# Four-layer hybrid attention network ending in a top-two mixture of experts

A Trainium2 kernel in Tile, and a series of changes to it. Each change is traced through the code, then its result is given.

The kernel carries 256 tokens of width 1024 through two attention layers and a second block that ends in an eight-expert feed-forward, `moe`. Most fp32 operands are split into `hi` and `lo` float32r parts by ScalarE and VectorE, and three TensorE products per weight tile accumulate in PSUM tiles tagged `mm`, `at` or `ov`. In `moe`, `gather` packs the rows of one expert with a selection matrix `Pe`, seven groups of 512 hidden columns feed `down`, and `scatter` returns a closure `add` that spreads the result back over `r`; it is held in `late` and run during the next expert, the last one after the loop. A conditional block, `moe_rest`, serves experts with more than 128 rows, after which `put` normalizes and stores `r`. Tile adds all the semaphores here, and each tag's slots are reused once every read and write of the earlier tile is done.

## The inputs

The reference program's inputs, by name, type and shape:

~~~text
x: float32 [1, 256, 1024]
p: float32 [2, 1, 256, 256]
positions: int32 [1, 256]
attn_norm: float32 [2, 1024]
w_in: float32 [2, 1024, 8004]
a_q_norm: float32 [2, 64]
a_k_norm: float32 [2, 64]
a_lambda: float32 [2, 4, 64]
a_subln: float32 [2, 128]
c_q_norm: float32 [2, 64]
c_k_norm: float32 [2, 64]
idx_k_norm: float32 [2, 64]
w_br_a: float32 [2, 512, 1024]
w_br_b: float32 [2, 512, 1024]
w_br_c: float32 [2, 512, 1024]
w_out: float32 [2, 1024, 1024]
mlp_norm: float32 [2, 1024]
w_up: float32 [2, 1024, 4096]
w_down: float32 [2, 4096, 1024]
ple_norm: float32 [2, 1024]
w_ple_gate: float32 [2, 1024, 1024]
w_ple_proj: float32 [2, 256, 1024]
ln_in_g_2: float32 [1024]
ln_in_b_2: float32 [1024]
w_in_2: float32 [2, 1024, 11776]
ret_w_out_2: float32 [2, 1024, 1024]
hgrn_lower_bounds_2: float32 [2, 1024]
hgrn_norm_g_2: float32 [2, 128]
hgrn_w_out_2: float32 [2, 1024, 1024]
swa_sinks_2: float32 [2, 16]
swa_w_out_2: float32 [2, 1024, 1024]
w_o_2: float32 [2, 1024, 1024]
ln_mix_g_2: float32 [2, 1024]
ln_mix_b_2: float32 [2, 1024]
ffn_w_gate_2: float32 [1, 1024, 2816]
ffn_w_up_2: float32 [1, 1024, 2816]
ffn_w_down_2: float32 [1, 2816, 1024]
moe_router_2: float32 [1, 1024, 8]
moe_w_gate_2: float32 [1, 8, 1024, 3584]
moe_w_up_2: float32 [1, 8, 1024, 3584]
moe_w_down_2: float32 [1, 8, 3584, 1024]
ln_ffn_g_2: float32 [2, 1024]
ln_ffn_b_2: float32 [2, 1024]
~~~

## The kernel

This version passes the check below. Parts that the changes do not touch are left out, as marked.

~~~python
import math
from contextlib import contextmanager
import ml_dtypes
import numpy as np
import concourse.bass as bass
import concourse.tile as tile
from concourse import mybir
from concourse._compat import with_exitstack
F32 = mybir.dt.float32
F32R = mybir.dt.float32r
BF16 = mybir.dt.bfloat16
I32 = mybir.dt.int32
ACT = mybir.ActivationFunctionType
ALU = mybir.AluOpType
AX = mybir.AxisListType
S = 256
D = 1024
KU = 2
NEG = -1.0e30
OUT = -3.0e38
EPS = 1e-6
LN_EPS = 1e-5
ALPHA = 4.0 ** 0.25
MAGIC = 12582912.0
# ... lines 25 to 77 left out
    cols["smask16"] = sm.reshape(128, 128)
    cols["zero16"] = np.zeros((128, 512), f)
    groups = {
        "c0": ("ident",),
        "c1": ("ntri", "none", "inv"),
        "c2": ("cen", "hmask", "indg", "decay", "rotc", "rots"),
        "c3": ("slot", "elt"),
        "h0": ("ident16", "cmask16", "smask16", "zero16"),
        "h3": ("stri16", "one16"),
    }
    off, arrays = {}, {}
    for g, keys in groups.items():
        n, parts = 0, []
        for key in keys:
            a = np.asarray(cols[key], dtype=ml_dtypes.bfloat16 if g[0] == "h" else f)
            off[key] = (g, n, a.shape[1])
            parts.append(a)
            n += a.shape[1]
        arrays[g] = np.ascontiguousarray(np.concatenate(parts, axis=1))
    return off, arrays
class Ker:
    COMMON = {"raw": 5, "whi": 5, "wlo": 5, "x": 2, "aT": 6, "row": 2}
    BLOCK1 = {"s4": 14, "s2": 8}
    BLOCK2 = {"s4": 14, "s2": 8}
    MOE = {"s4": 6, "s2": 4, "raw2": 9, "hp": 6, "s1": 4}
    PSUM = {"mm": 3, "tp": 2, "at": 2, "ov": 1}
    def __init__(self, ctx, tc, I, off):
        self.tc, self.nc, self.I, self.off = tc, tc.nc, I, off
        p = lambda name, **k: ctx.enter_context(tc.tile_pool(name=name, bufs=1, **k))
        self.constp = p("constp")
        self.commonp = p("commonp")
        self.smallp = ctx.enter_context(tc.tile_pool(name="smallp", bufs=8))
        self.psump = p("psump", space=bass.MemoryType.PSUM)
        self.phasep, self.bufs = None, dict(self.COMMON)
        self.c = {}
        self.rawtags, self.nraw = ("raw",), 0
        self.behind, self.powed = None, None
        self.pending = []
    @contextmanager
    def phase(self, name, bufs):
        with self.tc.tile_pool(name=name, bufs=1) as p:
            self.phasep, self.bufs = p, {**self.COMMON, **bufs}
            yield p
        self.phasep = None
    def tl(self, tag, shape, dt=F32, name=None):
        pool = self.commonp if tag in self.COMMON else self.phasep
        return pool.tile(shape, dt, tag=tag, name=name or tag, bufs=self.bufs[tag])
    def s4(self, shape, dt=F32, name="s4"):
        return self.tl("s4", shape, dt, name)
    def s2(self, shape, dt=F32, name="s2"):
        return self.tl("s2", shape, dt, name)
    def x2d(self, name):
        return self.tl("x", [128, 2, D], name=name)
    def ps(self, tag):
        return self.psump.tile([128, 512], F32, tag=tag, name="ps_" + tag, bufs=self.PSUM[tag])
    def small(self, shape, dt=F32, name="sm"):
        return self.smallp.tile(shape, dt, tag="sm%d" % (int(np.prod(shape[1:])) // 33), name=name)
    def consts(self, g, pool, eng):
        a = self.I[g]
        t = pool.tile([128, a.shape[1]], BF16 if g[0] == "h" else F32, name="cst_" + g)
        eng.dma_start(t, a)
        for k, (gg, o, m) in self.off.items():
            if gg == g:
                self.c[k] = t[:, o:o + m]
    def setup(self):
        self.consts("c0", self.constp, self.nc.sync)
        self.consts("h0", self.constp, self.nc.gpsimd)
        self.ident = self.c["ident"]
        self.mhalf = self.constp.tile([128, 16], F32, name="mhalf")
        self.nc.gpsimd.memset(self.mhalf, -0.5)
        self.ident16 = self.c["ident16"]
        self.cmask16 = self.c["cmask16"].rearrange("p (t k) -> p t k", t=2)
    def rep(self, ap1d, name):
        t = self.tl("row", [128, D], name=name)
        self.nc.gpsimd.dma_start(t, ap1d.partition_broadcast(128))
        return t
    def later(self, steps, fn):
        self.pending.append([steps, fn])
    def tick(self, steps=1):
        for p in list(self.pending):
            p[0] -= steps
            if p[0] <= 0:
                self.pending.remove(p)
                p[1]()
    def flush(self):
        while self.pending:
            self.tick(100)
    @staticmethod
    def run(gen):
        while True:
            try:
                next(gen)
            except StopIteration as e:
                return e.value
    @staticmethod
    def need(R, *keys):
        while any(k not in R for k in keys):
            yield "blocked"
    def weave(self, R, main, fill):
        def step():
            return next(fill, "end")
        for ask in main:
            if isinstance(ask, str):
                while ask not in R:
                    assert step() not in ("blocked", "end"), ask
            else:
                for _ in range(ask or 0):
                    if step() in ("blocked", "end"):
                        break
# ... lines 187 to 192 left out
    def order(self, first, then):
        self.tc.add_manual_dep(then.ins, first.ins.name, mybir.DependencyInfo(
            mybir.DependencyClass.NoSync, mybir.DependencyReason.DATA), reason="order")
    def log_tables(self, before, after):
        load = self.nc.scalar.preload_act_table_set("natural_log_exp_and_others")
        self.order(before, load)
        self.order(load, after())
    def rsqrt(self, ss, n, scale, eps):
# ... lines 201 to 204 left out
        if n <= 2:
            self.powed = nc.gpsimd.tensor_tensor(y, v, self.mhalf[:, 0:n], op=ALU.pow)
            return y
        i1 = self.small([128, n], I32, name="ri")
# ... lines 209 to 216 left out
    def split(self, hi, lo, src, scale=None):
        nc = self.nc
        if scale is None:
            nc.scalar.copy(hi, src)
            nc.vector.tensor_sub(lo, src, hi.bitcast(F32))
        else:
            nc.scalar.activation(hi, src, ACT.Copy, scale=scale)
            nc.vector.scalar_tensor_tensor(lo, src, scale, hi.bitcast(F32), op0=ALU.mult, op1=ALU.subtract)
    def tsplit(self, hi, lo, src, kt, scale=None):
        nc = self.nc
        p = self.ps("tp")
        for k in range(kt):
            nc.tensor.transpose(p[:, k * 128:(k + 1) * 128], src[:, k * 128:(k + 1) * 128], self.ident)
        self.split(hi, lo, p[:, 0:kt * 128].rearrange("p (k t) -> p k t", k=kt), scale)
    def y_parts(self, y, name, scale=None):
        hi = self.s4([128, 4, 256], F32R, name=name + "h")
        lo = self.s4([128, 4, 256], F32R, name=name + "l")
        for t in range(2):
            tt = slice(t * 128, (t + 1) * 128)
            self.tsplit(hi[:, :, tt], lo[:, :, tt], y[:, t], 4, scale)
        return hi, lo
    def parts_get(self, parts):
        def get(k, t):
            hi, lo = parts[k // 4]
            tt = slice(t * 128, (t + 1) * 128)
            return hi[:, k % 4, tt], lo[:, k % 4, tt]
        return get
    def wload(self, w, k0, kn, c0, n):
        nc = self.nc
        raw = self.tl(self.rawtags[self.nraw % len(self.rawtags)], [128, KU, 512], name="raw")
        self.nraw += 1
        hi = self.tl("whi", [128, KU, 512], F32R)
# ... lines 249 to 253 left out
        sub = nc.vector.tensor_sub(lo[:, 0:kn, 0:n], raw[:, 0:kn, 0:n], hi[:, 0:kn, 0:n].bitcast(F32))
        if self.behind is not None:
            self.order(self.behind, sub)
        return hi, lo
    def wrow(self, w, k):
        nc = self.nc
        raw = self.tl(self.rawtags[self.nraw % len(self.rawtags)], [128, 2, 512], name="raw")
        self.nraw += 1
        hi = self.tl("whi", [128, 2, 512], F32R)
        lo = self.tl("wlo", [128, 2, 512], F32R)
        nc.sync.dma_start(raw.rearrange("p a n -> p (a n)"), w[k * 128:(k + 1) * 128, :])
        nc.scalar.copy(hi, raw)
        nc.vector.tensor_sub(lo, raw, hi.bitcast(F32))
        return hi, lo
    def down(self, aT, w, ks, k_all, acc, ts=(0, 1), hold=False, evac=None):
        def products(k, hl, i, t):
            hi, lo = hl
            for cb in range(2):
                self.mm3(acc[i][cb], aT(k, t), hi[:, cb], lo[:, cb], k == 0, k == k_all - 1)
        held = []
        for k in ks:
            hl = self.wrow(w, k)
            if hold:
                held.append((k, hl))
                continue
            for i, t in enumerate(ts):
                products(k, hl, i, t)
            yield
        for i, t in enumerate(ts):
            for k, hl in held:
                products(k, hl, i, t)
            if evac is not None:
                for cb in range(2):
                    evac(t, cb, acc[i][cb])
    def dense_T(self, aT, w, kt, c0, n, tag):
        nc = self.nc
        ps = [self.ps(tag) for _ in range((n + 255) // 256)]
        for k0 in range(0, kt, KU):
            hi, lo = self.wload(w, k0, KU, c0, n)
            for k in range(k0, k0 + KU):
                ah, al = aT(k)
                for j in range(n // 128):
# ... lines 296 to 298 left out
                    nc.tensor.matmul(o, hi[:, k - k0, cj], ah, start=False, stop=False)
                    nc.tensor.matmul(o, hi[:, k - k0, cj], al, start=False, stop=(k == kt - 1 and (j % 2 == 1 or j == n // 128 - 1)))
            self.tick()
            yield
        return ps
    def mm3(self, out, a, whi, wlo, start, stop):
        nc = self.nc
        ah, al = a
        nc.tensor.matmul(out, ah, wlo, start=start, stop=False)
        nc.tensor.matmul(out, ah, whi, start=False, stop=False)
        nc.tensor.matmul(out, al, whi, start=False, stop=stop)
    def dense(self, aT, w, kt, c0, n, tag="mm", ts=(0, 1), ps=None, k_from=0, k_all=None, hold=0, evac=None):
        if ps is None:
            ps = [self.ps(tag) for _ in ts]
        last = (k_all or kt) - 1
        loads = list(range(0, kt, KU))
        held = []
# ... lines 316 to 327 left out
        for i, t in enumerate(ts):
            for j, kk in enumerate(held):
                for k, h, l in kk:
                    self.mm3(ps[i][:, 0:n], aT(k, t), h, l, k == 0, k == last)
                if j % 2:
                    self.tick()
                    yield
            if evac is not None:
                evac(t, ps[i])
        return ps
    def feeder(self, scale=None):
        parts = {}
        def put(t, c, src):
            if c not in parts:
                parts[c] = [self.tl("aT", [128, 4, 256], F32R, name="aT" + n) for n in "hl"]
            tt = slice(t * 128, (t + 1) * 128)
            hi, lo = parts[c]
            self.tsplit(hi[:, :, tt], lo[:, :, tt], src, 4, scale)
        def get(k, t=None):
            tt = slice(0, 256) if t is None else slice(t * 128, (t + 1) * 128)
            return tuple(p[:, k % 4, tt] for p in parts[k // 4])
        return put, get
    def rms_feeder(self, x, gain_ap):
        nc = self.nc
        gain = self.rep(gain_ap, "gain")
        feed, get = self.feeder()
        ss = self.small([128, 2, 2], name="xss")
        def put(t, c):
            cc = slice(c * 512, (c + 1) * 512)
            g = self.s2([128, 512], name="xg")
            nc.vector.tensor_mul(g, x[:, t, cc], gain[:, cc])
            feed(t, c, g)
            sq = self.s2([128, 512], name="xsq")
            nc.scalar.activation(sq, x[:, t, cc], ACT.Square, accum_out=ss[:, t, c:c + 1])
        def rstd():
            s = self.small([128, 2], name="xs")
            nc.vector.tensor_add(s, ss[:, :, 0], ss[:, :, 1])
            return self.rsqrt(s, 2, 1.0 / D, EPS)
        return put, get, rstd
    def ln_feeder(self, r, gname, bname, idx, done):
        nc, I = self.nc, self.I
        ga, ba = (I[gname], I[bname]) if idx is None else (I[gname][idx], I[bname][idx])
        g, b = self.rep(ga, "lng"), self.rep(ba, "lnb")
        st = self.small([128, 2, 2, 6], name="bst")
        seen = [0, 0]
        def put(t, c):
            cc = slice(c * 512, (c + 1) * 512)
            nc.vector.bn_stats(st[:, t, c], r[:, t, cc])
            seen[t] += 1
            if seen[t] < 2:
                return
            mv = self.small([128, 2], name="mv")
            nc.vector.bn_aggr(mv, st[:, t].rearrange("p a b -> p (a b)"))
            rs = self.rsqrt(mv[:, 1:2], 1, 1.0, LN_EPS)
            for c in range(2):
                cc = slice(c * 512, (c + 1) * 512)
                nc.vector.scalar_tensor_tensor(r[:, t, cc], r[:, t, cc], mv[:, 0:1], g[:, cc], op0=ALU.subtract, op1=ALU.mult)
                nc.vector.scalar_tensor_tensor(r[:, t, cc], r[:, t, cc], rs, b[:, cc], op0=ALU.mult, op1=ALU.add)
                done(t, c)
        return put
    def rope_tables(self, pool):
        nc, I = self.nc, self.I
        pi = self.small([128, 2], I32, name="pi")
        nc.gpsimd.dma_start(pi, I["positions"].rearrange("b (t p) -> p (b t)", p=128), allow_slow_non_contiguous=True)
        pf = self.small([128, 2], name="pf")
        nc.vector.tensor_copy(pf, pi)
        ang = pool.tile([128, 2, 32], F32, name="ang")
# ... lines 395 to 397 left out
        for nm, add, post in (("sin", 0.0, 0.0), ("cos", 0.25, math.pi / 2)):
# ... lines 399 to 409 left out
            o = pool.tile([128, 2, 32], F32, name="rope_" + nm)
            nc.scalar.activation(o, r, ACT.Sin)
            self.rope[nm] = o
        ns = pool.tile([128, 2, 32], F32, name="rope_ns")
        nc.vector.tensor_scalar(ns, self.rope["sin"], -1.0, None, op0=ALU.mult)
        self.rope["nsin"] = ns
    def rope_prep(self, i):
        nc, I = self.nc, self.I
        g = self.phasep.tile([128, 5, 64], F32, tag="rgain", name="rgain")
        for j, nm in enumerate(("a_q_norm", "a_k_norm", "c_q_norm", "c_k_norm", "idx_k_norm")):
            nc.gpsimd.dma_start(g[:, j, :], I[nm][i].partition_broadcast(128))
        tab = self.phasep.tile([128, 6, 2, 2, 64], F32, tag="rtab", name="rtab")
        cos, sin, nsin = self.rope["cos"], self.rope["sin"], self.rope["nsin"]
        for j in (5, 4, 2, 3, 0, 1):
            for hf in range(2):
# ... lines 425 to 427 left out
                if j == 5:
                    nc.gpsimd.tensor_copy(tab[:, 5, :, 0, d], cos)
                    nc.gpsimd.tensor_copy(tab[:, 5, :, 1, d], sn)
                else:
                    nc.gpsimd.tensor_tensor(tab[:, j, :, 0, d], cos, g[:, j, d].unsqueeze(1).to_broadcast([128, 2, 32]), op=ALU.mult)
                    nc.gpsimd.tensor_tensor(tab[:, j, :, 1, d], sn, g[:, j, o].unsqueeze(1).to_broadcast([128, 2, 32]), op=ALU.mult)
        return tab
    def rotate(self, out, w, tab, j, t, nh):
        nc = self.nc
        ct = tab[:, j, t, 0, :].unsqueeze(1).to_broadcast([128, nh, 64])
        st = tab[:, j, t, 1, :]
        m2 = self.s2([128, nh, 64], name="rm2")
        for hf in range(2):
            d = slice(32 * hf, 32 * hf + 32)
            o = slice(32 - 32 * hf, 64 - 32 * hf)
            nc.gpsimd.tensor_tensor(m2[:, :, d], w[:, :, o], st[:, d].unsqueeze(1).to_broadcast([128, nh, 32]), op=ALU.mult)
        nc.vector.tensor_mul(out, w, ct)
        nc.vector.tensor_add(out, out, m2)
    def head_rs(self, u, nh):
        nc = self.nc
        ss = self.small([128, 2 * nh], name="hss")
        for t in range(2):
            sq = self.s2([128, nh, 64], name="hsq")
            nc.scalar.activation(sq, u[:, t], ACT.Square)
            nc.vector.tensor_reduce(ss[:, t * nh:(t + 1) * nh], sq, axis=AX.X, op=ALU.add)
        return self.rsqrt(ss, 2 * nh, 1.0 / 64, EPS)
    def qk(self, R, key, aT, w, c0, rstd, tab, j, scale, hold=0):
        nc = self.nc
        ps = yield from self.dense(aT, w, 8, c0, 512, hold=hold)
# ... lines 457 to 467 left out
        def post():
            qT = self.s4([128, 4, 256], name=key + "T")
            for t in range(2):
                p = self.ps("tp")
                vf = v[:, t].rearrange("p h d -> p (h d)")
                for k in range(4):
                    nc.tensor.transpose(p[:, k * 128:(k + 1) * 128], vf[:, k * 128:(k + 1) * 128], self.ident)
                nc.scalar.activation(qT[:, :, t * 128:(t + 1) * 128], p.rearrange("p (k t) -> p k t", k=4), ACT.Copy, scale=scale)
            R[key] = qT
        self.later(1 if tab is None else 6, post)
    def vproj(self, aT, w, c0, rstd):
        nc = self.nc
        ps = yield from self.dense(aT, w, 8, c0, 512)
        v = self.s4([128, 2, 512], name="vv")
        for t in range(2):
            nc.scalar.activation(v[:, t], ps[t], ACT.Copy, scale=rstd[:, t:t + 1])
        return v
    def softmax_quad(self, t, ops, bias, nsink=None):
# ... lines 486 to 497 left out
        P = []
# ... lines 499 to 507 left out
    def chunk_bias(self, t):
        c0 = 128 * t + 64
        return (lambda z: z[:, :, c0:c0 + 64]), self.cmask16[:, 0, 64:128].unsqueeze(1).to_broadcast([128, 2, 64])
# ... lines 511 to 522 left out
    def pipeline(first, second, n, gaps):
        first(0)
        yield gaps[0]
        for i in range(n):
            if i + 1 < n:
                first(i + 1)
            yield gaps[1]
            second(i)
            yield gaps[2]
    def branch_b(self, qT, kT, v):
# ... lines 533 to 538 left out
        def strict(a):
            for d0, d1 in diag:
                nc.gpsimd.affine_select(a[:, :, d0:d1], a[:, :, d0:d1], [[0, 2], [1, 128]], ALU.is_ge, 0.0, base=-1, channel_multiplier=-1)
# ... lines 542 to 595 left out
        return [(hi, lo)]
    def index_proj(self, R, aT, w, rstd, tab):
        nc = self.nc
        ps = yield from self.dense(aT, w, 8, 4608, 324)
# ... lines 600 to 648 left out
    def branch_c(self, qT, kT, v, sel):
# ... lines 650 to 663 left out
        def values(i):
# ... lines 665 to 667 left out
            P = held.pop(i)
# ... lines 669 to 681 left out
    def lambdas(self, pool):
# ... lines 683 to 691 left out
        self.nlam = pool.tile([128, 2], F32, name="nlam")
# ... lines 693 to 696 left out
    def branch_a(self, qT, kT, v, i, gsub):
# ... lines 698 to 717 left out
        def values(j):
# ... lines 719 to 721 left out
            P = held.pop(j)
# ... lines 723 to 740 left out
    def gate(self, aT, w, c0, scale):
        nc = self.nc
        out = []
        for cb in range(2):
            ps = yield from self.dense(aT, w, 8, c0 + cb * 512, 512)
            g = self.s4([128, 2, 512], name="g")
            for t in range(2):
                nc.scalar.activation(g[:, t], ps[t], ACT.Tanh, scale=scale[t])
            out.append(g)
        return out
# ... lines 751 to 754 left out
            def evac(t, p):
                if first:
                    nc.vector.scalar_tensor_tensor(m[:, t, c], gates[cb][:, t], 1.0, p, op0=ALU.add, op1=ALU.mult)
                else:
                    tmp = self.s2([128, 512], name="mt")
                    nc.vector.scalar_tensor_tensor(tmp, gates[cb][:, t], 1.0, p, op0=ALU.add, op1=ALU.mult)
                    nc.vector.tensor_add(m[:, t, c], m[:, t, c], tmp)
                if put is not None:
                    put(t, cb, m[:, t, c])
            yield from self.dense(y, w, kt, cb * 512, 512, hold=4 if put is not None and cb else 0, evac=evac)
    def layer1(self, i, x, feed, nxt):
# ... lines 766 to 769 left out
        R = {}
        def rstd():
            R["rstd"] = rstd_of()
            R["hrs"] = self.small([128, 2], name="hrs")
            nc.vector.tensor_scalar(R["hrs"], R["rstd"], 0.5, None, op0=ALU.mult)
            return R["rstd"]
# ... lines 776 to 780 left out
        gsub = self.phasep.tile([128, 128], F32, tag="gsub", name="gsub")
# ... lines 782 to 786 left out
        def main():
            R["yb"] = self.parts_get((yield from self.branch_b(R["bq"], R["bk"], bv)))
            yield "cv"
            yield "ck"
            R["yc"] = self.parts_get((yield from self.branch_c(R["cq"], R["ck"], R["cv"], R["sel"])))
            yield "av"
            yield "ak"
            R["ya"] = self.parts_get((yield from self.branch_a(R["aq"], R["ak"], R["av"], i, gsub)))
# ... lines 795 to 814 left out
        x1 = self.x2d("x1")
        put, hT, rstd_m = self.rms_feeder(x1, I["mlp_norm"][i])
        for cb in range(2):
            c = slice(cb * 512, (cb + 1) * 512)
            def evac(t, p):
                nc.vector.tensor_add(x1[:, t, c], x[:, t, c], p)
                put(t, cb)
            run(self.dense(mT, I["w_out"][i], 8, cb * 512, 512, hold=4, evac=evac))
        x2 = self.x2d("x2")
        put, pT, rstd_p = self.rms_feeder(x2, I["ple_norm"][i])
        self.mlp(i, x1, hT, rstd_m, x2, put)
        return self.ple(i, x2, pT, rstd_p, nxt)
    def mlp(self, i, x, aT, rstd, x2, put):
        nc, I = self.nc, self.I
        r2 = self.small([128, 2], name="r2")
        acc = [[self.ps("mm" if (t, cb) != (1, 1) else "ov") for cb in range(2)] for t in range(2)]
        wu, wd = I["w_up"][i], I["w_down"][i]
        prev = None
        def down(g, hT, **k):
            self.run(self.down(lambda k, t: hT(k - 4 * g, t), wd, range(4 * g, 4 * g + 4), 32, acc, **k))
        for g in range(8):
            if g == 0:
                ps = self.run(self.dense(aT, wu, 8, 0, 512, tag="at", hold=4))
                rs = rstd()
                nc.vector.tensor_mul(r2, rs, rs)
                h = self.s4([128, 2, 512], name="hh")
# ... lines 841 to 857 left out
        def evac(t, cb, p):
            c = slice(cb * 512, (cb + 1) * 512)
            nc.vector.scalar_tensor_tensor(x2[:, t, c], p, r2[:, t:t + 1], x[:, t, c], op0=ALU.mult, op1=ALU.add)
            put(t, cb)
        down(*prev, hold=True, evac=evac)
    def ple(self, i, x, aT, rstd, nxt):
        nc, I = self.nc, self.I
        pr = self.s2([128, 2, 256], name="pr")
        nc.gpsimd.dma_start(pr, I["p"][i].rearrange("b (t q) d -> q (b t) d", q=128))
        hi = self.s2([128, 2, 256], F32R, name="pTh")
        lo = self.s2([128, 2, 256], F32R, name="pTl")
        for t in range(2):
            self.tsplit(hi[:, :, t * 128:(t + 1) * 128], lo[:, :, t * 128:(t + 1) * 128], pr[:, t], 2)
        pT = lambda k, t: (hi[:, k, t * 128:(t + 1) * 128], lo[:, k, t * 128:(t + 1) * 128])
        pw = []
        for cb in range(2):
            ps = self.run(self.dense(pT, I["w_ple_proj"][i], 2, cb * 512, 512))
            o = self.s4([128, 2, 512], name="pw")
            for t in range(2):
                nc.scalar.activation(o[:, t], ps[t], ACT.Copy, scale=0.5)
            pw.append(o)
        hrs = self.small([128, 2], name="hrs")
        x3 = self.x2d("x3")
        put, feed = nxt(x3)
        for cb in range(2):
            c = slice(cb * 512, (cb + 1) * 512)
            def evac(t, p):
                if (t, cb) == (0, 0):
                    nc.vector.tensor_scalar(hrs, rstd(), 0.5, None, op0=ALU.mult)
                th = self.s2([128, 512], name="th")
                nc.scalar.activation(th, p, ACT.Tanh, scale=hrs[:, t:t + 1])
                nc.vector.scalar_tensor_tensor(th, th, 1.0, pw[cb][:, t], op0=ALU.add, op1=ALU.mult)
                nc.vector.tensor_add(x3[:, t, c], x[:, t, c], th)
                put(t, cb)
            self.run(self.dense(aT, I["w_ple_gate"][i], 8, cb * 512, 512, hold=4, evac=evac))
        return x3, feed
    def load_x(self):
        x = self.x2d("x0")
        put, get, rstd = self.rms_feeder(x, self.I["attn_norm"][0])
        for t in range(2):
            (self.nc.sync, self.nc.scalar)[t].dma_start(x[:, t], self.I["x"][0, t * 128:(t + 1) * 128, :])
        for t in range(2):
            for c in range(2):
                put(t, c)
        return x, (get, rstd)
    def block1_tables(self):
        self.consts("c1", self.phasep, self.nc.gpsimd)
        self.rope_tables(self.phasep)
        self.lambdas(self.phasep)
    def block1(self, nxt):
        x, feed = self.load_x()
        def again(x3):
            put, get, rstd = self.rms_feeder(x3, self.I["attn_norm"][1])
            return put, (get, rstd)
        x, feed = self.layer1(0, x, feed, again)
        return self.layer1(1, x, feed, nxt)
    def tokmajor(self, aT, w, c0, name):
        ps = yield from self.dense(aT, w, 8, c0, 512)
        o = self.s4([128, 2, 512], name=name)
        for t in range(2):
            self.nc.scalar.copy(o[:, t], ps[t])
        return o
    def silu_gate(self, aT, w, c0, name):
        nc = self.nc
        ps = yield from self.dense(aT, w, 8, c0, 512)
        o = self.s4([128, 2, 512], name=name)
        for t in range(2):
            nc.scalar.activation(o[:, t], ps[t], ACT.Tanh, scale=0.5)
            nc.vector.scalar_tensor_tensor(o[:, t], o[:, t], 1.0, ps[t], op0=ALU.add, op1=ALU.mult)
        return o
    def heads_rms(self, y, nh, d):
        nc = self.nc
        ss = self.small([128, 2 * nh], name="yss")
        for t in range(2):
            sq = self.s2([128, nh, d], name="ysq")
            nc.scalar.activation(sq, y[:, t].rearrange("p (h d) -> p h d", h=nh), ACT.Square)
            nc.vector.tensor_reduce(ss[:, t * nh:(t + 1) * nh], sq, axis=AX.X, op=ALU.add)
        return self.rsqrt(ss, 2 * nh, 1.0 / d, EPS).rearrange("p (t h) -> p t h", t=2)
    def lower_bounds(self):
        nc, I = self.nc, self.I
        b = [self.s4([128, D], name="hb%d" % j) for j in range(2)]
        for j in range(2):
            nc.gpsimd.dma_start(b[j], I["hgrn_lower_bounds_2"][j].partition_broadcast(128))
        m = self.s4([128, D], name="hbm")
        s = self.s4([128, D], name="hbs")
# ... lines 943 to 953 left out
    def hgrn_gates(self, z, copy, hb, lbs):
# ... lines 955 to 957 left out
        nc.vector.scalar_tensor_tensor(e, z, -1.0, z, op0=ALU.mult, op1=ALU.max)
        exp = lambda: nc.scalar.activation(e, e, ACT.Exp, scale=-1.0)
        if hb == 0:
            self.log_tables(copy, exp)
# ... lines 962 to 966 left out
        nc.vector.scalar_tensor_tensor(lf, z, 0.0, e, op0=ALU.min, op1=ALU.subtract)
        if lbs is not None:
            lnlb, ln1m = lbs
            nc.vector.tensor_add(lf, lf, ln1m[:, cc].unsqueeze(1).to_broadcast([128, 2, 512]))
        nc.gpsimd.tensor_tensor(k, lf, z, op=ALU.subtract)
        nc.scalar.activation(k, k, ACT.Exp)
        yield 1
        if lbs is not None:
            lnlb = lnlb[:, cc].unsqueeze(1).to_broadcast([128, 2, 512])
            mx = self.s4([128, 2, 512], name="hmx")
# ... lines 977 to 991 left out
        G = self.small([128, 4, 8], name="hG")
# ... lines 993 to 1000 left out
    def hgrn_scan(self, q, k, v, G):
# ... lines 1002 to 1032 left out
        V = None
        for t in range(2):
            o = self.ps("ov")
            a, qg = op[t]
            for j in range(4):
# ... lines 1038 to 1050 left out
                if n < 7:
# ... lines 1052 to 1058 left out
                    V = Vn
# ... lines 1060 to 1070 left out
    def rot2(self, R, key, aT, w, c0):
# ... lines 1072 to 1087 left out
        def post():
            qT = self.s4([128, 4, 256], name=key + "T")
            for t in range(2):
                p = self.ps("tp")
                for h in range(4):
                    nc.tensor.transpose(p[:, h * 128:(h + 1) * 128], ms[t][:, h], self.ident)
                nc.scalar.copy(qT[:, :, t * 128:(t + 1) * 128], p.rearrange("p (k t) -> p k t", k=4))
            R[key] = qT
        self.later(3, post)
    def retention(self, qT, kT, vv, hp, y):
        nc = self.nc
        dec = self.c["decay"].rearrange("p (h q) -> p h q", h=4)
# ... lines 1100 to 1127 left out
        def post():
            kT = self.s4([128, 4, 256], name="skT")
            for t in range(2):
                p = self.ps("tp")
                for g in range(4):
                    nc.tensor.transpose(p[:, g * 128:(g + 1) * 128], kd[:, t, g].rearrange("p a d -> p (a d)"), self.ident)
                nc.scalar.copy(kT[:, :, t * 128:(t + 1) * 128], p.rearrange("p (g t) -> p g t", g=4))
            R["sk"] = kT, v
# ... lines 1136 to 1176 left out
    def layer2(self, layer, h, aT, nxt):
        nc, I = self.nc, self.I
        w = I["w_in_2"][layer]
        R = {}
# ... lines 1181 to 1278 left out
            def evac(t, p):
                nc.vector.scalar_tensor_tensor(r[:, t, c], h[:, t, c], ALPHA, p, op0=ALU.mult, op1=ALU.add)
                put(t, cb)
            self.run(self.dense(mT, I["w_o_2"][layer], 8, cb * 512, 512, hold=4, evac=evac))
        return r
    def ffn(self, h, aT, nxt):
        nc, I = self.nc, self.I
        wg, wu, wd = I["ffn_w_gate_2"][0], I["ffn_w_up_2"][0], I["ffn_w_down_2"][0]
# ... lines 1287 to 1312 left out
        r = self.x2d("rf")
        put = nxt(r)
        get = self.parts_get(hT)
        for cb in range(2):
            c = slice(cb * 512, (cb + 1) * 512)
            def evac(t, p):
                nc.vector.scalar_tensor_tensor(r[:, t, c], h[:, t, c], ALPHA, p, op0=ALU.mult, op1=ALU.add)
                put(t, cb)
            self.run(self.dense(get, wd, 22, cb * 512, 512, hold=4, evac=evac))
        return r
    def route(self, aT, rw):
        nc = self.nc
        l = self.small([128, 2, 8], name="lg")
        for t in range(2):
            p = self.ps("ov")
            for k in range(8):
                ah, al = aT(k, t)
# ... lines 1330 to 1333 left out
        A = self.phasep.tile([128, 2, 8], F32, name="rtA")
        W = self.phasep.tile([128, 2, 8], F32, name="rtW")
        C = self.phasep.tile([128, 2, 8], F32, name="rtC")
# ... lines 1337 to 1349 left out
        chosen = nc.vector.tensor_scalar(A, rk, 2.0, None, op0=ALU.is_lt)
        p = self.ps("ov")
        stri, one = self.c["stri16"], self.c["one16"]
        nc.tensor.matmul(p[:, 0:8], stri, A16[:, 0], start=True, stop=True)
# ... lines 1354 to 1360 left out
        cnt = self.phasep.tile([128, 1], I32, name="cnt")
# ... lines 1362 to 1374 left out
    def gather(self, e, A, C, hp, first):
        nc = self.nc
        P = self.tl("s1", [128, 2, 128], BF16, name="Pe")
# ... lines 1378 to 1385 left out
        for k0 in range(0, 8, 4):
            p = self.ps("tp")
            for k in range(4):
                kk = slice((k0 + k) * 128, (k0 + k + 1) * 128)
                parts = [(t, j) for t in range(2) for j in range(3)]
                for n, (t, j) in enumerate(parts):
                    nc.tensor.matmul(p[:, k * 128:(k + 1) * 128], hp[j][t][:, kk], P[:, t], start=(n == 0), stop=(n == 5))
            x.append(self.tl("aT", [128, 2, 4, 128], F32R, name="xe"))
            self.split(x[-1][:, 0], x[-1][:, 1], p.rearrange("p (k s) -> p k s", k=4))
        PT = self.tl("s1", [128, 2, 128], F32R, name="PeT")
        p = self.ps("tp")
        for t in range(2):
            nc.tensor.matmul(p[:, t * 128:(t + 1) * 128], P[:, t], self.ident16, start=True, stop=True)
        nc.scalar.copy(PT, p[:, 0:256].rearrange("p (t s) -> p t s", t=2))
        return (lambda k, t: (x[k // 4][:, 0, k % 4], x[k // 4][:, 1, k % 4])), PT
    def scatter(self, r, e, W, PT, y):
        nc = self.nc
        hi = self.s4([128, D], F32R, name="yeh")
        lo = self.s4([128, D], F32R, name="yel")
        for cb in range(2):
            c = slice(cb * 512, (cb + 1) * 512)
            self.split(hi[:, c], lo[:, c], y[cb])
        def add():
            for cb in range(2):
                for t in range(2):
                    c = slice(cb * 512, (cb + 1) * 512)
                    p = self.ps("ov")
                    nc.tensor.matmul(p, PT[:, t], lo[:, c], start=True, stop=False)
                    nc.tensor.matmul(p, PT[:, t], hi[:, c], start=False, stop=True)
                    nc.vector.scalar_tensor_tensor(r[:, t, c], p, W[:, t, e:e + 1], r[:, t, c], op0=ALU.mult, op1=ALU.add)
        return add
    def moe(self, h, aT, hp, rw, nxt):
        nc, I = self.nc, self.I
        A, W, C, cnt, weights, chosen = self.route(aT, rw)
        r = self.x2d("rm")
        late = None
        nextx = self.gather(0, A, C, hp, 0)
        weights()
        for t in range(2):
            nc.vector.tensor_scalar(r[:, t], h[:, t], ALPHA, None, op0=ALU.mult)
        for e in range(8):
            xT, PT = nextx
            wg, wu, wd = I["moe_w_gate_2"][0, e], I["moe_w_up_2"][0, e], I["moe_w_down_2"][0, e]
            acc = []
            def down(g, T):
                if not acc:
                    acc.extend(self.ps("at") for _ in range(2))
                self.run(self.down(lambda k, t: (T[:, 0, k - 4 * g], T[:, 1, k - 4 * g]), wd,
                                   range(4 * g, 4 * g + 4), 28, [acc], ts=(0,)))
            prev = None
            for g in range(7):
                self.behind = chosen if (e, g) == (0, 0) else None
                pg = self.run(self.dense(xT, wg, 8, g * 512, 512, ts=(0,)))[0]
                self.behind = None
                a = self.s2([128, 512], name="ma")
                nc.scalar.activation(a, pg, ACT.Tanh, scale=0.5)
                nc.vector.scalar_tensor_tensor(a, a, 1.0, pg, op0=ALU.add, op1=ALU.mult)
                pu = self.run(self.dense(xT, wu, 8, g * 512, 512, ts=(0,)))[0]
                nc.vector.tensor_mul(a, a, pu)
                if g == 1 and late is not None:
                    late()
                if g == 6 and e < 7:
                    nextx = self.gather(e + 1, A, C, hp, 0)
                if prev is not None:
                    down(*prev)
                T = self.s4([128, 2, 4, 128], F32R, name="mhT")
                self.tsplit(T[:, 0], T[:, 1], a, 4)
                prev = (g, T)
            down(*prev)
            late = self.scatter(r, e, W, PT, acc)
        late()
        n = nc.values_load(cnt[0:1, 0:1])
        with self.tc.If(n > 128):
            self.moe_rest(r, A, W, C, hp)
        put = nxt(r)
        for t in range(2):
            for c in range(2):
                put(t, c)
    def moe_rest(self, r, A, W, C, hp):
        nc, I = self.nc, self.I
        for e in range(8):
            xT, PT = self.gather(e, A, C, hp, 128)
            xf = self.s4([128, 8, 128], name="xf")
            for k in range(8):
                xh, xl = xT(k, 0)
                nc.vector.tensor_add(xf[:, k], xh.bitcast(F32), xl.bitcast(F32))
            wg, wu, wd = I["moe_w_gate_2"][0, e], I["moe_w_up_2"][0, e], I["moe_w_down_2"][0, e]
            acc = [self.ps("at") for _ in range(2)]
            def plain(p, a, w, kt, c0, k_from, k_all):
                for k0 in range(0, kt, KU):
                    raw = self.tl("raw", [128, KU, 512], name="raw")
                    b = (k_from + k0) * 128
                    nc.sync.dma_start(raw, w[b:b + KU * 128, c0:c0 + 512].rearrange("(k p) n -> p k n", p=128))
                    for k in range(KU):
                        kk = k_from + k0 + k
                        nc.tensor.matmul(p, a(k0 + k), raw[:, k], start=(kk == 0), stop=(kk == k_all - 1))
            for g in range(7):
                pg = self.ps("mm")
                plain(pg, lambda k: xf[:, k], wg, 8, g * 512, 0, 8)
                a = self.s2([128, 512], name="ma")
                nc.scalar.activation(a, pg, ACT.Tanh, scale=0.5)
                nc.vector.scalar_tensor_tensor(a, a, 1.0, pg, op0=ALU.add, op1=ALU.mult)
                pu = self.ps("mm")
                plain(pu, lambda k: xf[:, k], wu, 8, g * 512, 0, 8)
                nc.vector.tensor_mul(a, a, pu)
                T = self.s2([128, 4, 128], name="mT")
                p = self.ps("tp")
                for k in range(4):
                    nc.tensor.transpose(p[:, k * 128:(k + 1) * 128], a[:, k * 128:(k + 1) * 128], self.ident)
                nc.scalar.copy(T, p.rearrange("p (k s) -> p k s", k=4))
                for cb in range(2):
                    plain(acc[cb], lambda k: T[:, k], wd, 4, cb * 512, 4 * g, 28)
            self.scatter(r, e, W, PT, acc)()
    def feed_into(self, r, gname, bname, idx):
        feed, get = self.feeder()
        put = self.ln_feeder(r, gname, bname, idx, lambda t, c: feed(t, c, r[:, t, c * 512:(c + 1) * 512]))
        return put, get
    def block2(self, h, aT, out):
        nc, I = self.nc, self.I
        with self.phase("block2p", self.BLOCK2) as pool:
            self.consts("c2", pool, nc.gpsimd)
            R = {}
            def to_ffn(r):
                put, R["f"] = self.feed_into(r, "ln_mix_g_2", "ln_mix_b_2", 0)
                return put
            def to_layer(r):
                put, R["l"] = self.feed_into(r, "ln_ffn_g_2", "ln_ffn_b_2", 0)
                return put
            def to_moe(r):
                put, R["m"] = self.feed_into(r, "ln_mix_g_2", "ln_mix_b_2", 1)
                return put
# ... lines 1517 to 1519 left out
        with self.phase("moep", self.MOE) as pool:
            self.consts("c3", pool, nc.gpsimd)
            self.consts("h3", pool, nc.gpsimd)
            raw = self.small([128, 8, 8], name="rtw")
            nc.gpsimd.dma_start(raw, I["moe_router_2"][0].rearrange("(k p) e -> p k e", p=128))
            rw = pool.tile([128, 8, 16], F32R, name="rw")
            self.split(rw[:, :, 0:8], rw[:, :, 8:16], raw)
            self.rawtags = ("raw", "raw2", "raw2")
            hp = [[], [], []]
            for t in range(2):
                rest = self.s4([128, D], name="hrest")
                b = [self.tl("hp", [128, D], BF16, name="hp%d" % j) for j in range(3)]
                nc.scalar.copy(b[0], h[:, t])
                self.order(self.powed, nc.gpsimd.tensor_tensor(rest, h[:, t], b[0], op=ALU.subtract))
                nc.scalar.copy(b[1], rest)
                nc.gpsimd.tensor_tensor(b[2], rest, b[1], op=ALU.subtract)
                for j in range(3):
                    hp[j].append(b[j])
            def to_out(r):
                def done(t, c):
                    cc = slice(c * 512, (c + 1) * 512)
                    (nc.sync, nc.scalar)[c].dma_start(out[0, t * 128:(t + 1) * 128, cc], r[:, t, cc])
                return self.ln_feeder(r, "ln_ffn_g_2", "ln_ffn_b_2", 1, done)
            self.moe(h, R["m"], hp, rw, to_out)
@with_exitstack
def chain_kernel(ctx, tc, I, out, off):
    k = Ker(ctx, tc, I, off)
    k.setup()
    with k.phase("block1p", k.BLOCK1):
        h, aT = k.block1(lambda x3: k.feed_into(x3, "ln_in_g_2", "ln_in_b_2", None))
    k.block2(h, aT, out)
def kernel(**inputs):
# ... lines 1552 to 1558 left out
    for name, a in named.items():
        arrays[f"in_{name}_dram"] = a
        aps[name] = nc.dram_tensor(f"in_{name}_dram", a.shape, mybir.dt.from_np(a.dtype), kind="ExternalInput").ap()
    out = nc.dram_tensor("out_0_dram", (1, S, D), F32, kind="ExternalOutput").ap()
# ... lines 1563 to 1567 left out
~~~

## The check

Each version is built for the chip and then run in the instruction-level simulator with its race detector on. The run must end, and the outputs must be finite and agree with the reference within bounds. A version can fail by a data race (a PSUM bank conflict among them), a semaphore race, a deadlock, NaN or inf, wrong values, a read of memory that it has not written, or a refusal by the build. The simulator fills memory that was never written with NaN and refuses most reads of bytes that still belong to an earlier tile. Tile gives a tile its slot at its first write; tiles of one tag take their slots in the order in which the code first writes them, while other ready work may be reordered; a deadlock over slots is found when the kernel is built.

## Change 1, to the kernel above

~~~diff
--- before.py
+++ after.py
@@ -147,9 +147,9 @@
         self.nc.gpsimd.memset(self.mhalf, -0.5)
         self.ident16 = self.c["ident16"]
         self.cmask16 = self.c["cmask16"].rearrange("p (t k) -> p t k", t=2)
-    def rep(self, ap1d, name):
+    def rep(self, ap1d, name, eng=None):
         t = self.tl("row", [128, D], name=name)
-        self.nc.gpsimd.dma_start(t, ap1d.partition_broadcast(128))
+        (eng or self.nc.gpsimd).dma_start(t, ap1d.partition_broadcast(128))
         return t
     def later(self, steps, fn):
         self.pending.append([steps, fn])
@@ -347,9 +347,9 @@
             tt = slice(0, 256) if t is None else slice(t * 128, (t + 1) * 128)
             return tuple(p[:, k % 4, tt] for p in parts[k // 4])
         return put, get
-    def rms_feeder(self, x, gain_ap):
-        nc = self.nc
-        gain = self.rep(gain_ap, "gain")
+    def rms_feeder(self, x, gain_ap, eng=None):
+        nc = self.nc
+        gain = self.rep(gain_ap, "gain", eng)
         feed, get = self.feeder()
         ss = self.small([128, 2, 2], name="xss")
         def put(t, c):
@@ -893,9 +893,10 @@
         return x3, feed
     def load_x(self):
         x = self.x2d("x0")
-        put, get, rstd = self.rms_feeder(x, self.I["attn_norm"][0])
-        for t in range(2):
-            (self.nc.sync, self.nc.scalar)[t].dma_start(x[:, t], self.I["x"][0, t * 128:(t + 1) * 128, :])
+        rows = lambda t: self.I["x"][0, t * 128:(t + 1) * 128, :]
+        self.nc.sync.dma_start(x[:, 0], rows(0))
+        put, get, rstd = self.rms_feeder(x, self.I["attn_norm"][0], self.nc.scalar)
+        self.nc.sync.dma_start(x[:, 1], rows(1))
         for t in range(2):
             for c in range(2):
                 put(t, c)
@@ -1405,11 +1406,11 @@
         for cb in range(2):
             c = slice(cb * 512, (cb + 1) * 512)
             self.split(hi[:, c], lo[:, c], y[cb])
-        def add():
-            for cb in range(2):
-                for t in range(2):
+        def add(tag="ov", put=None):
+            for t in range(2):
+                for cb in range(2):
                     c = slice(cb * 512, (cb + 1) * 512)
-                    p = self.ps("ov")
+                    p = self.ps(tag)
                     nc.tensor.matmul(p, PT[:, t], lo[:, c], start=True, stop=False)
                     nc.tensor.matmul(p, PT[:, t], hi[:, c], start=False, stop=True)
                     nc.vector.scalar_tensor_tensor(r[:, t, c], p, W[:, t, e:e + 1], r[:, t, c], op0=ALU.mult, op1=ALU.add)
@@ -1453,7 +1454,7 @@
                 prev = (g, T)
             down(*prev)
             late = self.scatter(r, e, W, PT, acc)
-        late()
+        late("mm")
         n = nc.values_load(cnt[0:1, 0:1])
         with self.tc.If(n > 128):
             self.moe_rest(r, A, W, C, hp)
~~~

The change lets `rep` and `rms_feeder` take a DMA queue, reorders `load_x`'s loads, makes `add` loop over `t` outermost, and runs the last `late` on `mm` PSUM tiles. Two things are to be checked: whether `mm` slots are free when the last `add` first writes them, and whether `put` in `load_x` reads `x0` and `gain` only after their loads land.

The `mm` tag has 3 slots. Expert 7's last users of it are `pg` and `pu`, and the final read, `nc.vector.tensor_mul(a, a, pu)`, stands before `tsplit`, the closing `down(*prev)` and `scatter`. `late("mm")` then takes four tiles of 512 fp32 columns, each written by two matmuls and read by one `scalar_tensor_tensor`. The fourth takes the slot that the first read releases, and that read needs only its own product, `W` and one quarter of `r`. No product waits for a later one. The four quarters are disjoint, so putting `t` outermost changes no sum.

In `load_x`, `nc.sync` loads `x[:, 0]` and `x[:, 1]`, and `nc.scalar` loads `gain`. `rms_feeder` reads nothing of `x` when called; the reads are in `put`, which is called after all three loads. Tile makes each read wait for its loads' semaphores. The Trainium skill, "DMA: Bandwidth & Descriptors", states that the full count of 16 means all data has landed, whichever queue issued it.

Verdict: it passes the check.

Result: the version passed the check.

## Change 2, on top of change 1

~~~diff
--- before.py
+++ after.py
@@ -1414,6 +1414,8 @@
                     nc.tensor.matmul(p, PT[:, t], lo[:, c], start=True, stop=False)
                     nc.tensor.matmul(p, PT[:, t], hi[:, c], start=False, stop=True)
                     nc.vector.scalar_tensor_tensor(r[:, t, c], p, W[:, t, e:e + 1], r[:, t, c], op0=ALU.mult, op1=ALU.add)
+                    if put is not None:
+                        put(t, cb)
         return add
     def moe(self, h, aT, hp, rw, nxt):
         nc, I = self.nc, self.I
@@ -1454,14 +1456,10 @@
                 prev = (g, T)
             down(*prev)
             late = self.scatter(r, e, W, PT, acc)
-        late("mm")
         n = nc.values_load(cnt[0:1, 0:1])
         with self.tc.If(n > 128):
             self.moe_rest(r, A, W, C, hp)
-        put = nxt(r)
-        for t in range(2):
-            for c in range(2):
-                put(t, c)
+        late("mm", nxt(r))
     def moe_rest(self, r, A, W, C, hp):
         nc, I = self.nc, self.I
         for e in range(8):
~~~

The change moves the last expert's `late` after the `If` block and has its `add` call `put` after each quarter of `r`, replacing the separate loop. Two things are to be checked: whether the `s4` and `s1` slots keep expert 7's `yeh`, `yel` and `PeT` intact through `moe_rest`, and whether `r[:, t]` is complete in both halves before `put` normalizes it.

Expert 7's `yeh`, `yel` and `PeT` are last read by its `add`, which `late("mm", nxt(r))` now places after the block. Every `Pe` ended inside its `gather`, and expert 6's `PeT` was read at `g == 1` of expert 7. At `with self.tc.If(n > 128):` one of the 4 `s1` slots is therefore held and 3 are free.

`moe_rest` calls `gather` eight times, 16 `s1` tiles rotating through all 4 slots. Tile schedules a conditional body as one unit with nothing outside interleaved, so those slots must be free at entry. The block waits for `PeT`; `PeT` waits for the `add`; the `add` needs `mm` tiles that are first written after the block's own `pg` and `pu`. The circle closes at build time, whatever `n` is. `yeh` and `yel` likewise hold 2 of 6 `s4` slots, but the body's first tile is `Pe`, so `s1` is met first.

For `r`, `put(t, 0)` only runs `bn_stats`; `put(t, 1)` brings `seen[t]` to 2 after both halves are updated. That order holds, but the schedule cannot be built.

Verdict: it deadlocks.

Result: the version deadlocked.

~~~text
DeadlockException: Deadlock detected!
Tile Pe_28128 (needed by I-28127, BassTileConditionalBlock from kernel.py::1460) is waiting for a slot of tag 's1' of pool 'moep' (bufs=4); only 1 of that tag's slots is held (by PeT_26875), but this control-flow block can't start until as many are free as its body uses.
If the tiles on a line above must be live at the same time, raise bufs= for their tag or give some of them another tag.
  line 1562, in kernel: with tile.TileContext(nc, schedule_with_timeline_sim=True) as tc:
~~~

## Change 3, on top of change 1

~~~diff
--- before.py
+++ after.py
@@ -1414,6 +1414,8 @@
                     nc.tensor.matmul(p, PT[:, t], lo[:, c], start=True, stop=False)
                     nc.tensor.matmul(p, PT[:, t], hi[:, c], start=False, stop=True)
                     nc.vector.scalar_tensor_tensor(r[:, t, c], p, W[:, t, e:e + 1], r[:, t, c], op0=ALU.mult, op1=ALU.add)
+                    if put is not None:
+                        put(t, cb)
         return add
     def moe(self, h, aT, hp, rw, nxt):
         nc, I = self.nc, self.I
@@ -1454,7 +1456,6 @@
                 prev = (g, T)
             down(*prev)
             late = self.scatter(r, e, W, PT, acc)
-        late("mm")
         n = nc.values_load(cnt[0:1, 0:1])
         with self.tc.If(n > 128):
             self.moe_rest(r, A, W, C, hp)
~~~

The change lets `add` call an optional `put` after each quarter of `r`, and removes the `late("mm")` call that followed the expert loop. Two things are to be checked: whether every `add` returned by `scatter` in `moe`, expert 7's included, is run once, and whether `r` holds all expert contributions when the `put` loop after `nxt(r)` reads it.

`scatter` runs at the end of each pass of `for e in range(8):`, so `moe` makes 8 closures and keeps the newest in `late`. The one call left is `late()` under `if g == 1 and late is not None:`. At expert 0 `late` is `None`; at experts 1 to 7 it runs the closure of the expert before. That is 7 calls, for experts 0 to 6. The closure made at expert 7 is never called: its `split` fills `yeh` and `yel`, and no matmul reads them. The new `put` argument stays `None` in every call.

Before `put = nxt(r)` the writers of `r` are the `ALPHA` scaling, those seven `add` runs and `moe_rest`. `moe_rest` runs only for `n > 128`, gathers with 128 where the loop passes 0, and calls closures of its own, so it does not supply the missing product. The `put` loop thus normalizes and stores `r` without the main pass's term weighted by `W[:, t, 7:8]`. All accesses are ordered and finite, but each row routed to expert 7 in the main pass lacks that expert's output.

Verdict: it gives wrong values.

Result: the version gave wrong values.

~~~text
output 0 (1, 256, 1024): relative error 5.457e-02 (under 2e-2 is asked for); farthest at (0, 249, 457): 0.5001404881477356 for -0.16030976176261902
~~~

## Change 4, on top of change 1

~~~diff
--- before.py
+++ after.py
@@ -893,10 +893,9 @@
         return x3, feed
     def load_x(self):
         x = self.x2d("x0")
-        rows = lambda t: self.I["x"][0, t * 128:(t + 1) * 128, :]
-        self.nc.sync.dma_start(x[:, 0], rows(0))
-        put, get, rstd = self.rms_feeder(x, self.I["attn_norm"][0], self.nc.scalar)
-        self.nc.sync.dma_start(x[:, 1], rows(1))
+        put, get, rstd = self.rms_feeder(x, self.I["attn_norm"][0])
+        for t in range(2):
+            (self.nc.sync, self.nc.scalar)[t].dma_start(x[:, t], self.I["x"][0, t * 128:(t + 1) * 128, :])
         for t in range(2):
             for c in range(2):
                 put(t, c)
@@ -1414,6 +1413,8 @@
                     nc.tensor.matmul(p, PT[:, t], lo[:, c], start=True, stop=False)
                     nc.tensor.matmul(p, PT[:, t], hi[:, c], start=False, stop=True)
                     nc.vector.scalar_tensor_tensor(r[:, t, c], p, W[:, t, e:e + 1], r[:, t, c], op0=ALU.mult, op1=ALU.add)
+                    if put is not None:
+                        put(t, cb)
         return add
     def moe(self, h, aT, hp, rw, nxt):
         nc, I = self.nc, self.I
@@ -1454,7 +1455,7 @@
                 prev = (g, T)
             down(*prev)
             late = self.scatter(r, e, W, PT, acc)
-        late("mm")
+        late()
         n = nc.values_load(cnt[0:1, 0:1])
         with self.tc.If(n > 128):
             self.moe_rest(r, A, W, C, hp)
~~~

The change restores `load_x`'s earlier load order and queues, gives `add` an optional `put` call, and runs the last `late` on the default `ov` tag. Two things are to be checked: whether the single `ov` slot is released between the four products of the last `add`, and whether `put` in `load_x` reads `x0` and `gain` only after their loads land.

`PSUM` gives `ov` one slot. In the last `add` each of the four products takes `self.ps(tag)`, writes it with two matmuls and reads it with one `scalar_tensor_tensor`; no step holds two `ov` tiles. That read depends on its own matmuls, `W` and one quarter of `r`, so it always completes and frees the slot for the next product. The earlier `late()` calls, at `g == 1`, follow the same pattern and precede it. The fourth read stands before the `If`, so `ov`, `PeT`, `yeh` and `yel` are all released ahead of the block. `late()` passes no `put`, so the new branch is not taken, and the loop after `nxt(r)` calls `put` once per quarter.

In `load_x`, `rep` gets no `eng` and loads `gain` on `nc.gpsimd`; `nc.sync` loads `x[:, 0]` and `nc.scalar` loads `x[:, 1]`. The calls of `put` come after all three. `nc.vector.tensor_mul(g, x[:, t, cc], gain[:, cc])` and the `ACT.Square` read tiles those transfers write, and Tile makes each wait for its writers' completion semaphores.

Verdict: it passes the check.

Result: the version passed the check.

## Change 5, on top of change 1

~~~diff
--- before.py
+++ after.py
@@ -1414,6 +1414,8 @@
                     nc.tensor.matmul(p, PT[:, t], lo[:, c], start=True, stop=False)
                     nc.tensor.matmul(p, PT[:, t], hi[:, c], start=False, stop=True)
                     nc.vector.scalar_tensor_tensor(r[:, t, c], p, W[:, t, e:e + 1], r[:, t, c], op0=ALU.mult, op1=ALU.add)
+                    if put is not None:
+                        put(t, cb)
         return add
     def moe(self, h, aT, hp, rw, nxt):
         nc, I = self.nc, self.I
@@ -1458,10 +1460,7 @@
         n = nc.values_load(cnt[0:1, 0:1])
         with self.tc.If(n > 128):
             self.moe_rest(r, A, W, C, hp)
-        put = nxt(r)
-        for t in range(2):
-            for c in range(2):
-                put(t, c)
+        late("mm", nxt(r))
     def moe_rest(self, r, A, W, C, hp):
         nc, I = self.nc, self.I
         for e in range(8):
~~~

The change lets `add` call `put` after each quarter of `r`, and replaces the final `put` loop with `late("mm", nxt(r))`, keeping the `late("mm")` before the `If`. Two things are to be checked: whether expert 7's output enters `r` exactly once, and whether its `yeh`, `yel` and `PeT` keep their slots until the last `add` reads them after `moe_rest`.

`late` after the loop is expert 7's closure, and it is now called twice: by `late("mm")` before the block and by `late("mm", nxt(r))` after it. Both runs multiply the same `PT` by the same `hi` and `lo` and add the product, weighted by `W[:, t, e:e + 1]`, to `r`. Expert 7 would enter `r` twice.

The second call also makes that `add` the last reader of `PeT`, `yeh` and `yel`. At `with self.tc.If(n > 128):` every other `s1` tile has ended, so `PeT` holds 1 of 4 slots and 3 are free. The body calls `gather` eight times, 16 `s1` tiles rotating through all 4 slots, and Tile schedules it as one unit, so all 4 must be free at entry. The block waits for `PeT`; `PeT` waits for the second `add`; that `add` needs `mm` tiles first written after the block's own `pg` and `pu`. The circle closes. `yeh` and `yel` also hold 2 of 6 `s4` slots, but `Pe` is the body's first tile. The double sum is never computed, because the build stops first.

Verdict: it deadlocks.

Result: the version deadlocked.

~~~text
DeadlockException: Deadlock detected!
Tile Pe_28144 (needed by I-28143, BassTileConditionalBlock from kernel.py::1461) is waiting for a slot of tag 's1' of pool 'moep' (bufs=4); only 1 of that tag's slots is held (by PeT_26875), but this control-flow block can't start until as many are free as its body uses.
If the tiles on a line above must be live at the same time, raise bufs= for their tag or give some of them another tag.
  line 1563, in kernel: with tile.TileContext(nc, schedule_with_timeline_sim=True) as tc:
~~~
